# A change to a kernel

A Trainium2 kernel in raw Bass. Each change is traced through the code before it is run; then its result is given, and at the end why.

## The inputs

From the reference program:

~~~python
D_MODEL = 2048
BATCH = 1
SEQ = 256
DEPTH = 2
FFN_HIDDEN = ((8 * D_MODEL + 3 * 256 - 1) // (3 * 256)) * 256
SC_WIDTH = D_MODEL // 2
SC_KERNEL = 3
DN_HEADS = 8
DN_HEAD_DIM = 128
DN_WIDTH = DN_HEADS * DN_HEAD_DIM
DN_CONV = 4
DN_CHUNK = 64
HY_WIDTHS = [SC_WIDTH, SC_WIDTH, SC_WIDTH, 3 * DN_WIDTH, DN_WIDTH, DN_HEADS, DN_HEADS]
HY_COLS = sum(HY_WIDTHS)
NSA_HEADS = 16
NSA_KV_HEADS = 4
NSA_HEAD_DIM = 128
NSA_KV_WIDTH = NSA_KV_HEADS * NSA_HEAD_DIM
CMP_BLOCK = 32
CMP_STRIDE = 16
CMP_HIDDEN = 2 * NSA_HEAD_DIM
SEL_BLOCK = 64
N_SELECT = 16
WINDOW = 512
SEL_Q_BLOCK = 16
WIN_Q_BLOCK = 128
NSA_WIDTHS = [NSA_HEADS * NSA_HEAD_DIM] + [NSA_KV_WIDTH] * 6 + [3 * NSA_HEADS]
NSA_COLS = sum(NSA_WIDTHS)
ATTN_SCALE = NSA_HEAD_DIM ** -0.5
ROPE_THETA = 10000.0
LN_EPS = 1e-5
NORM_EPS = 1e-6
NEG_INF = -1e30
DEEPNORM_ALPHA = (2 * DEPTH) ** 0.25
DEEPNORM_BETA = (8 * DEPTH) ** -0.25
N_EVEN = (DEPTH + 1) // 2
N_ODD = DEPTH // 2
~~~

The reference program's inputs, by name, type and shape:

~~~text
x: float32 [1, 256, 2048]
positions: int32 [1, 256]
ln_mix_g: float32 [2, 2048]
ln_mix_b: float32 [2, 2048]
ln_ffn_g: float32 [2, 2048]
ln_ffn_b: float32 [2, 2048]
ffn_w_in: float32 [2, 2048, 11264]
ffn_w_out: float32 [2, 5632, 2048]
hy_w_in: float32 [1, 2048, 7184]
sc_conv_w: float32 [1, 3, 1024]
dn_conv_w: float32 [1, 4, 3072]
dn_a_log: float32 [1, 8]
dn_dt_bias: float32 [1, 8]
dn_norm_w: float32 [1, 128]
hy_w_out: float32 [1, 2048, 2048]
nsa_w_in: float32 [1, 2048, 5168]
cmp_pos_k: float32 [1, 32, 128]
cmp_w1_k: float32 [1, 4096, 256]
cmp_w2_k: float32 [1, 256, 128]
cmp_pos_v: float32 [1, 32, 128]
cmp_w1_v: float32 [1, 4096, 256]
cmp_w2_v: float32 [1, 256, 128]
nsa_w_out: float32 [1, 2048, 2048]
~~~

## The kernel

This version passes the check below. Parts that the changes do not touch are left out, as marked.

~~~python
from contextlib import ExitStack
import numpy as np
import concourse.bass as bass
from concourse import mybir
F32 = mybir.dt.float32
F32R = mybir.dt.float32r
I32 = mybir.dt.int32
ALU = mybir.AluOpType
ACT = mybir.ActivationFunctionType
AX = mybir.AxisListType
ds = bass.ds
P = 128
D = 2048
KT = D // P
SEQ = 256
NT = SEQ // P
DEPTH = 2
FFN = ((8 * D + 3 * 256 - 1) // (3 * 256)) * 256
FT = FFN // P
CH = 512
SC = D // 2
SCK, DNK = 3, 4
DNH = 8
NH, NG = 16, 4
HPG = NH // NG
DH = 128
CMPB, STRIDE = 32, 16
NCMP = SEQ // STRIDE - CMPB // STRIDE + 1
NCG = NCMP * NG
CMPH = 2 * DH
ALPHA = (2 * DEPTH) ** 0.25
LN_EPS, NORM_EPS = 1e-5, 1e-6
NEG = -1e30
SCALE = DH ** -0.5
TWO_PI_1 = 6.28125
TWO_PI_2 = float(np.float32(2 * np.pi - 6.28125))
TWO_PI_3 = float(2 * np.pi - 6.28125 - TWO_PI_2)
# ... lines 38 to 46 stand in the diff
def at(c, i=None, per=0):
    return c if i is None else i * per + c
class Plan:
    def __init__(self):
        self.slab, self.chunk = {}, {}
        s = c = 0
        for name, slabs, chunks in (
            ("qkv", 24, 6), ("ba", 1, 1), ("sc", 24, 6), ("z0", 4, 1), ("z1", 4, 1), ("out0", 16, 0),
            ("ffn0", 88, 22), ("fout0", FT, 0),
            ("vs", 4, 1), ("kc", 4, 1), ("vc", 4, 1), ("gates", 1, 1), ("w1k", 4, 1), ("kvk", 4, 1), ("w1v", 4, 1), ("kv", 8, 2),
            ("q", 16, 4), ("out1", 16, 0),
            ("ffn1", 88, 22), ("fout1", FT, 0),
        ):
            self.slab[name], self.chunk[name] = s, c
            s, c = s + slabs, c + chunks
def trunk(nc, x_in, positions, ln_mix_g, ln_mix_b, ln_ffn_g, ln_ffn_b, ffn_w_in, ffn_w_out,
          hy_w_in, sc_conv_w, dn_conv_w, dn_a_log, dn_dt_bias, dn_norm_w, hy_w_out,
          nsa_w_in, cmp_pos_k, cmp_w1_k, cmp_w2_k, cmp_pos_v, cmp_w1_v, cmp_w2_v, nsa_w_out,
          inv_freq, ln_by_feature, end_positions, x_by_feature, gc_rows, beta_rows, out, stop=None):
    plan = Plan()
    S, C = plan.slab, plan.chunk
    ctx = ExitStack()
    with ctx:
        def sem(name):
            return ctx.enter_context(nc.semaphore(name))
        place = [16512]
        def sb(name, shape, dt=F32, offset=None):
            size = 4 * int(np.prod(shape[1:]))
            if offset is None:
                offset = place[0]
                place[0] += (size + 31) // 32 * 32
            return nc.alloc_sbuf_tensor_at(name, shape, dt, offset=offset)
        raw = sb("raw", [P, RAW_SLOTS, 2048])
# ... lines 80 to 161 left out
        ksT = part(2 * NG * SEQ, "p (b h t) -> p b h t", b=2, h=NG)
        gates_out = ksT[:, 0, 0, :]
        vs = part(2 * NT * 512, "p (b t n) -> p b t n", b=2, t=NT)
        kcT = part(2 * NG * SEQ, "p (b h t) -> p b h t", b=2, h=NG)
# ... lines 166 to 169 left out
        used += NG * DH
# ... lines 171 to 192 left out
        v_cmp = sb("v_cmp", [P, NG * DH], F32R, offset=big_at + 4 * 10944)
# ... lines 194 to 201 left out
        def unit_no(g, t, b, k=0):
            return 8 * g + 3 * t + (1 if b is None else 2 + (t + 1) * b + k)
        def scaled_no(g, t, b):
            return 3 * (2 * g + t) + (1 if b is None else 2 + b)
# ... lines 206 to 215 left out
        def wide(c):
            return *pair(c), bank[4 + 2 * (c % 2)], bank[5 + 2 * (c % 2)]
        halves_staged = sem("halves_staged")
        slab_in = [sem(f"slab_in{n}") for n in range(RAW_SLOTS)]
        first_in = [sem(f"first_in{n}") for n in range(RAW_SLOTS)]
        tile_w_in = [sem(f"tile_w_in{k}") for k in range(FINE)]
# ... lines 222 to 276 left out
        for g in range(NG):
# ... lines 278 to 281 left out
            if g < NG - 1:
                uses([("q", 2 * g + 2 + a) for a in range(2)])
            uses([("ao", g, 1)])
            if g < NG - 1:
# ... lines 286 to 297 left out
        OUTER = (("out0", KT), ("fout0", FT), ("out1", KT), ("fout1", FT))
        TAIL = 3
        FIRST = D // 2 - D // 8
        EARLY = {"out0": KT // 2, "out1": KT - HPG}
# ... lines 302 to 309 left out
        for (name, kts), slots in zip(OUTER, SPARES):
            for p, k in enumerate(slots):
                if k is not None:
# ... lines 313 to 322 left out
        PAIRS = FFN // CH
# ... lines 324 to 348 left out
        hands([("blocks", b) for b in range(2)] + [("keys",)] + [("rope", b) for b in ("ks", "kw", *range(NG))])
# ... lines 350 to 356 left out
        for g in range(NG):
            told([("scores", g, 1, b) for b in range(3)])
            if g < NG - 1:
                told([("rope", g + 1)] + [("scores", g + 1, 0, b) for b in range(3)])
        def exps_done(g, t, b):
            return 21 + 3 * (2 * g + t) + b + 1
        @block.sync
        def _(sp):
            def slab(s, src, view, i=None, per=0):
                if s >= RAW_SLOTS:
                    sp.wait_ge(w_lo_ready, at(2 * (s - RAW_SLOTS) + 2, i, 2 * per))
                sp.dma_start(view(raw[:, s % RAW_SLOTS, :]), src).then_inc(slab_in[s % RAW_SLOTS], 16)
            def as_in(v):
                return v.rearrange("p (k n) -> p k n", k=4)
            def cols(w, quad, col):
                return w[quad * 512:(quad + 1) * 512, col].rearrange("(k p) n -> p k n", p=P)
            def small(name, w):
                lo = w.shape[-1] - P
                slab(S[name], w[:, lo:lo + P].rearrange("(k p) n -> p k n", p=P),
                     lambda v: v.rearrange("p (k n) -> p k n", k=KT))
            def chunk(s, w, col, i=None, per=0):
                for quad in range(4):
                    slab(s + quad, cols(w, quad, col), as_in, i, per)
            def outer(name, w, n):
                with sp.Fori(0, n // 4) as i:
                    for j in range(4):
                        slab(S[name] + j, w[ds(i * 512 + j * P, P), :], lambda v: v, i, 4)
            def ffn(name, layer):
                w = ffn_w_in[layer]
                for j in range(2):
                    chunk(S[name] + 4 * j, w, slice(j * FFN, j * FFN + CH))
                with sp.Fori(0, 5) as i:
                    for n in range(4):
                        chunk(S[name] + 8 + 4 * n, w, ds(i * 2 * CH + (n // 2 + 1) * CH + (n % 2) * FFN, CH), i, 16)
# ... lines 391 to 398 stand in the diff
                if p >= X_BY_ACT:
                    sp.dma_start(yt[:, v, :], x_by_feature[:, v, :]).then_inc(xt_in[p], 16)
                sp.dma_start(as_in(raw[:, quad, :])[:, 2 * hf:2 * hf + 2, :], cols(w, quad, slice(3 * SC, 3 * SC + CH))[:, 2 * hf:2 * hf + 2, :])\
                  .then_inc((slab_in if hf else first_in)[quad], 16)
            chunk(S["qkv"] + 4, w, slice(3 * SC + CH, 3 * SC + 2 * CH))
            with sp.Fori(0, 2) as i:
                for j in range(2):
                    chunk(S["qkv"] + 8 + 4 * j, w, ds(i * 2 * CH + 3 * SC + (2 + j) * CH, CH), i, 8)
            small("ba", w)
            for j in range(2):
                for n, lo in enumerate((SC, 2 * SC, 0)):
                    chunk(S["sc"] + 12 * j + 4 * n, w, slice(lo + j * CH, lo + (j + 1) * CH))
            for j in range(2):
                chunk(S["z0"] + 4 * j, w, slice(6144 + j * CH, 6144 + (j + 1) * CH))
            def early_outer(name, w):
                for col in range(2):
                    for k in range(0, EARLY[name], 2):
                        slab(S[name] + (EARLY[name] * col + k) // 2,
                             w[k * P:(k + 2) * P, col * 1024:(col + 1) * 1024].rearrange("(k p) n -> p k n", p=P),
                             lambda v: v.rearrange("p (k n) -> p k n", k=2))
                for k in range(EARLY[name], KT):
                    slab(S[name] + k, w[k * P:(k + 1) * P, :], lambda v: v)
            early_outer("out0", hy_w_out[0])
            ffn("ffn0", 0)
            if stop != "l0":
                w = nsa_w_in[0]
                chunk(S["vs"], w, slice(3072 + CH, 3072 + 2 * CH))
                for b, name in enumerate(("kc", "vc")):
                    chunk(S[name], w, slice(2048 + b * CH, 2048 + (b + 1) * CH))
                small("gates", w)
                for name, w1, rest in (("w1k", cmp_w1_k, ((S["kvk"], 0),)), ("w1v", cmp_w1_v, ((S["kv"], 2), (S["kv"] + 4, 3)))):
                    for q in range(4):
                        slab(S[name] + q, w1[0][q * 1024:(q + 1) * 1024, :].rearrange("(l p) n -> p l n", p=P),
                             lambda v: v.rearrange("p (l n) -> p l n", l=8))
                    for s, col in rest:
                        chunk(s, w, slice(3072 + col * CH, 3072 + (col + 1) * CH))
                for j in range(4):
                    chunk(S["q"] + 4 * j, w, slice(j * CH, (j + 1) * CH))
                early_outer("out1", nsa_w_out[0])
                ffn("ffn1", 1)
            pieces = [(0, slice(0, FIRST), out_ready, 1), (0, slice(FIRST, D), out_by_pool, 1)]
            pieces += [(1, slice(c * CH, (c + 1) * CH), out_ready, 2 + c) for c in range(4)]
            for t, col, by, n in pieces:
                sp.wait_ge(by, n)
                sp.dma_start(out[0, t * P:(t + 1) * P, col], x[:, t, col]).then_inc(out_done, 16)
            sp.wait_ge(out_done, 16 * len(pieces))
        @block.gpsimd
        def _(pool):
# ... lines 447 to 453 left out
            def select(ap, pattern, base, mult, fill):
                own(pool.affine_select(out=ap, in_=ap, pattern=pattern, compare_op=ALU.is_ge, fill=fill,
                                       base=base, channel_multiplier=mult))
            own(pool.memset(ident[:, :], 0.0))
            pool.affine_select(out=ident[:, :], in_=ident[:, :], pattern=[[-1, P]], compare_op=ALU.not_equal, fill=1.0,
# ... lines 459 to 503 left out
            if stop != "l0":
                for t in range(NT):
                    for m, v, fill in ((neg_cmp, 0.0, NEG), (ok_cmp, 1.0, 0.0)):
                        own(pool.memset(m[:, t, :], v))
                        select(m[:, t, :], [[-STRIDE, NCMP]], t * P - (CMPB - 1), 1, fill)
                for m, n in ((pick_blocks, NCG), (pick_gates, 3 * NH)):
                    own(pool.memset(m[:, :], 0.0))
                    for base in (0, -n):
                        own(pool.affine_select(out=m[:, :], in_=m[:, :], pattern=[[-1, n]], compare_op=ALU.not_equal, fill=1.0,
# ... lines 513 to 536 left out
        A0 = {"out0": 0, "fout0": KT, "out1": KT + FT, "fout1": 2 * KT + FT}
        all_split = {2 * (S["out0"] + KT) - 6: A0["out0"] + KT, 2 * (S["fout0"] + FT) + 2: A0["fout0"] + 40, 2 * (S["out1"] + KT) - 1: A0["out1"] + KT}
        def half_of(h):
            return raw[:, h // 2 % RAW_SLOTS, h % 2 * 1024:h % 2 * 1024 + 1024]
        def outer_src(name):
            return hT if name[0] == "f" else qT if name == "out1" else yt
        @block.scalar
        def _(act):
            h_next = [0]
            def halves(count, i=None, per=0):
                for _ in range(count):
                    h = h_next[0]
                    if h >= 2 * total_slabs:
                        return
                    if h < 2 * RAW_SLOTS:
                        act.wait_ge((slab_in if h % 2 else first_in)[h // 2], 16)
                    elif h % 2 == 0:
                        act.wait_ge(slab_in[h // 2 % RAW_SLOTS], at(16 * (h // 2 // RAW_SLOTS + 1), i, 2 * per))
                    if before_in_slot[h] is not None:
                        act.wait_ge(half_used, at(before_in_slot[h] + 1, i, per))
                    if h in all_split:
                        act.wait_ge(a_lo_ready, all_split[h])
                    if h in gates_halves:
                        src = half_of(h).rearrange("p (k n) -> p k n", n=P)[:, :, P - N_GATES:]
                        act.activation(gates_of(h)[:, :, 0:N_GATES], src, ACT.Copy).then_inc(w_hi_ready, 1)
                    else:
                        act.activation(weights_of(h)[0], half_of(h), ACT.Copy).then_inc(w_hi_ready, 1)
                    h_next[0] += 1
# ... lines 565 to 571 left out
            def early_split(name, kt):
                act.wait_ge(half_used, 2 * S[name])
                if name == "out1":
                    for t in range(NT):
                        wait_sp_read(act, ("ao", kt // HPG, t))
                act.activation(xt_hi[:, kt, :], outer_src(name)[:, kt, :], ACT.Copy).then_inc(a_hi_ready, 1)
            def late_halves(name, n):
                for kt in range(EARLY[name]):
                    if kt < n - EARLY[name]:
                        early_split(name, EARLY[name] + kt)
# ... lines 582 to 584 left out
            def outer(name, n):
                src = outer_src(name)
                def split(kt, i=None):
                    act.wait_ge(half_used, at(2 * (S[name] + kt) - 6, i, 8))
                    col = kt if i is None else ds(i * 4 + kt, 1)
                    s_ = src[:, col, :]
                    act.activation(a_hi[:, kt % 4, :], s_, ACT.Copy).then_inc(a_hi_ready, 1)
                def quad(kt, i=None):
                    for j in range(4):
                        if kt + j + 2 < n:
                            split(kt + j + 2, i)
                        halves(2 if kt + j < n - 2 or i is not None else 0, i, 8)
# ... lines 597 to 647 left out
                turned_hi(n, 1, 0)
                turned_hi(n, 1, 1)
                turned_y(n, 1, 3)
                turned_hi(n, 1, 2)
                turned_hi(n, 1, 3)
            def ffn(layer):
                c0 = C[f"ffn{layer}"]
                def gate(c, n, i=None):
                    b = chunk_in(c, i, 2)
                    if n:
                        act.wait_ge(pair_free[(c - 1) % 2], at((c - 1) // 2 + 1, i, 2))
                    for t in range(NT):
                        ins = act.activation(sg[:, t, :], b[t][:, :], ACT.Silu)
                    ins.then_inc(pair_free[c % 2], 1)
                halves(3)
                gate(c0, 0)
                halves(8)
                def body(i):
                    for n in range(2):
                        halves(8, i, 32)
                        gate(c0 + 2 + 2 * n, 1 + n, i)
                        halves(8, i, 32)
                loop_over(4, 32, body)
                for n in range(PAIRS - 2, PAIRS):
                    halves(8)
                    gate(c0 + 2 * n, n)
                    halves(8 if n < PAIRS - 1 else 6)
                outer(f"fout{layer}", FT)
            def last_cols(name, n):
                return sp_bank(name)[:, 0:SEQ].rearrange("p (t m) -> p t m", t=NT)[:, :, P - n:]
            for p in range(X_BY_ACT):
                v = slice(2 * p, 2 * p + 2)
# ... lines 680 to 686 stand in the diff
                    act.activation(xt_hi[:, k:k + 2, :], yt[:, k:k + 2, :], ACT.Copy).then_inc(xt_hi_ready, 1)
            h_next[0] = FINE // 2
            halves(1)
            for p in range(FINE // 2, 8):
                act.wait_ge(xt_in[p], 16)
                act.activation(xt_hi[:, 2 * p:2 * p + 2, :], yt[:, 2 * p:2 * p + 2, :], ACT.Copy).then_inc(xt_hi_ready, 1)
                if p < 7:
                    halves(1)
            def qkv_turn(k, i=None):
                for j in range(2):
                    halves(LEAD if k + j == 0 else 8, i, 16)
                    c = C["qkv"] + 2 * k + j
                    chunk_in(c, i, 1)
                    b = wide(c)
                    act.wait_ge(stage_free, at(2 * k + j + 1, i, 2))
                    for f in range(4):
                        ins = act.activation(conv_in[:, j, f, :], b[f][:, 0:SEQ], ACT.Copy)
                    ins.then_inc(halves_staged, 1)
            qkv_turn(0)
            loop_over(2, 16, lambda i: qkv_turn(1, i))
            halves(2)
            act.activation(ba_out, chunk_in(C["ba"])[0][:, 0:SEQ], ACT.Copy).then_inc(pair_free[C["ba"] % 2], 1)
            n_from = [0]
            def done(ins):
                n_from[0] += 1
                ins.then_inc(from_act, 1)
            def square(u):
                act.activation(norm_sq, qkvT[:, 2 * u:2 * u + 2, :].rearrange("p f (a t) -> p (f a) t", a=2),
                               ACT.Square).then_inc(act_done, 1)
            def norm(u):
                wait_sp(act, ("norm", u))
                if u:
# ... lines 719 to 799 left out
            for n in range(len(BLOCKS)):
                for t, hh in units:
                    if n == len(BLOCKS) - 1:
# ... lines 803 to 806 left out
                        continue
# ... lines 808 to 821 left out
            for kt in range(EARLY["out0"]):
                early_split("out0", kt)
# ... lines 824 to 874 left out
            def keys_or_values(n, c):
                chunk_in(c)
                for f, b in enumerate(wide(c)):
# ... lines 878 to 923 left out
            keep_values(1, C["kv"] + 1)
            def exps(g, t, parts):
                kn = (t + 1) * P
                nmax, sums = softmax_row(t, 0), softmax_row(t, 1)
                for n in parts:
                    act.wait_ge(for_act, FA[("scores", g, t, n)])
                    v = sc_buf[t][n - 1][:, 0:HPG * kn].rearrange("p (h n) -> p h n", h=HPG) if n else sc_cmp[t]
                    for h in range(HPG):
                        ins = act.activation(v[:, h, :], v[:, h, :], ACT.Exp, bias=nmax[:, 4 * n + h:4 * n + h + 1],
                                             accum_out=sums[:, 4 * n + h:4 * n + h + 1])
                    done(ins)
            def values_hi(g):
                act.activation(v_split[:, 0, :, :, :], vs[:, :, :, g * DH:(g + 1) * DH], ACT.Copy).then_inc(v_hi_ready, 1)
            def compressed_hi(g, t):
                name = ("cT", g, t)
                wait_sp(act, name)
                for rows in (slice(0, NCMP), ROW_V):
                    ins = act.activation(p_cmp[rows, :], sp_bank(name)[0:NCMP, :], ACT.Copy)
                ins.then_inc(p_hi_ready, 1)
            def branch_hi(g, t, b):
                for k in range(t + 1):
                    name = ("pT", g, t, b, k)
                    wait_sp(act, name)
                    act.activation(p_slots[2 * b + k][0], sp_bank(name)[:, :], ACT.Copy).then_inc(p_hi_ready, 1)
            def heads_out(g, t):
                put(("ao", g, t), qT[:, 4 * g:4 * g + 4, t * P:(t + 1) * P])
            halves(8)
            rope_stage(C["q"], 25)
            halves(3)
            c = C["kv"] + 1
            act.wait_ge(pair_free[c % 2], c // 2 + 1)
            values_hi(0)
# ... lines 956 to 964 stand in the diff
                for b in range(2):
                    branch_hi(g, 0, b)
                exps(g, 1, (2,))
                halves(2)
                heads_out(g, 0)
                if g == NG - 1:
                    for kt in range(8, EARLY["out1"]):
                        early_split("out1", kt)
# ... lines 973 to 981 stand in the diff
                if g == NG - 2:
                    for kt in range(2, 8):
                        early_split("out1", kt)
# ... lines 985 to 990 stand in the diff
            ln(2)
            ffn(1)
            root(3, 0)
            act.wait_ge(nmr_ready, NT * 3 + 1)
            v = x[:, 0, FIRST:]
            act.activation(v, v, ACT.Identity, bias=nmr[:, 0:1], scale=rstd[:, 0:1]).then_inc(x_normed, 1)
            root(3, 1)
        @block.vector
        def _(dv):
            h_next = [0]
            n_own, n_pe, n_act = [0], [0], [0]
            def own(ins, i=None, per=0):
                n_own[0] += 1
                ins.then_inc(dve, 1)
                dv.wait_ge(dve, at(n_own[0], i, per))
            def to_act(ins):
                n_act[0] += 1
                ins.then_inc(for_act, 1)
            marks = [0]
            def mark():
                marks[0] += 1
                return dv.memset(sm[:, 0, marks[0] % 16:marks[0] % 16 + 1], 0.0)
            def to_pe(ins, name):
                n_pe[0] += 1
                assert FP[name] == n_pe[0]
                ins.then_inc(for_pe, 1)
            def halves(count, i=None, per=0):
                for _ in range(count):
                    h = h_next[0]
                    if h >= 2 * total_slabs:
                        return
                    hi, lo = weights_of(h)
                    src = half_of(h)
                    if h in gates_halves:
                        src = src.rearrange("p (k n) -> p k n", n=P)[:, :, P - N_GATES:]
                        hi, lo = (gates_of(h)[:, :, n * N_GATES:(n + 1) * N_GATES] for n in range(2))
                    dv.wait_ge(w_hi_ready, at(h + 1, i, per))
                    dv.tensor_tensor(lo, src, hi.bitcast(F32), ALU.subtract).then_inc(w_lo_ready, 1)
                    h_next[0] += 1
# ... lines 1030 to 1041 left out
            def chunk_joined(c, n, dst, i=None, per=0):
                dv.wait_ge(halves_staged, at(n, i, 2 * per))
                for f, b in enumerate(wide(c)):
# ... lines 1045 to 1051 left out
            def early_split(name, kt):
                dv.wait_ge(a_hi_ready, A0[name] + kt + 1)
                dv.tensor_tensor(xt_lo[:, kt, :], outer_src(name)[:, kt, :], xt_hi[:, kt, :].bitcast(F32), ALU.subtract)\
                  .then_inc(a_lo_ready, 1)
            def late_halves(name, n):
                for kt in range(EARLY[name]):
                    if kt < n - EARLY[name]:
                        early_split(name, EARLY[name] + kt)
# ... lines 1060 to 1062 left out
            def outer(name, n, between, turn):
                src = outer_src(name)
                def split(kt, i=None):
                    dv.wait_ge(a_hi_ready, at(A0[name] + kt + 1, i, 4))
                    col = kt if i is None else ds(i * 4 + kt, 1)
# ... lines 1068 to 1070 left out
                def quad(kt, i=None, turn=None):
                    for j in range(4):
                        if kt + j + 2 < n:
                            split(kt + j + 2, i)
                        for k in range(2 if kt + j < n - 2 or i is not None else 0):
# ... lines 1076 to 1086 left out
            def moments(n, t, c):
                if 4 * t + c < 7:
                    dv.wait_ge(bank_whole, 7 * n + 4 * t + c + 1)
                else:
                    dv.wait_ge(half_used, 2 * (S[("out0", "fout0", "out1", "fout1")[n]] + (FT if n % 2 else KT)))
                v = x[:, t, c * CH:(c + 1) * CH]
# ... lines 1093 to 1160 left out
            def last_ln(n):
# ... lines 1162 to 1168 left out
                pieces = [x[:, 1, c * CH:(c + 1) * CH] for c in range(4)]
                def centred(c):
                    own(dv.scalar_tensor_tensor(pieces[c], pieces[c], mv[:, 1, 0:1], gb[:, 0, c * CH:(c + 1) * CH], ALU.subtract, ALU.mult))
                centred(0)
                inverse(n, 1)
                for c in range(4):
                    dv.scalar_tensor_tensor(pieces[c], pieces[c], rstd[:, 1:2], gb[:, 1, c * CH:(c + 1) * CH], ALU.mult, ALU.add)\
# ... lines 1176 to 1219 left out
            for k in range(FINE):
                cols = slice(k % 2 * CH, (k % 2 + 1) * CH)
# ... lines 1222 to 1229 left out
            h_next[0] = FINE // 2
            halves(1)
            for p in range(FINE // 2, 8):
# ... lines 1233 to 1256 left out
            def qkv_turn(k, i=None):
                for j in range(2):
# ... lines 1259 to 1261 left out
                    def w(f, tap):
                        n = 32 * k + 16 * j + 4 * f + tap
                        return misc_w[:, n:n + 1] if i is None else misc_w[:, ds(i * 32 + n, 1)]
                    f0 = 8 * k + 4 * j
                    conv(qkvT[:, f0:f0 + 4, :] if i is None else qkvT[:, ds(i * 8 + f0, 4), :], conv_in[:, j, :, :], w, DNK, i, 6, 16, (0, 1, 2))
# ... lines 1267 to 1395 left out
            for n in range(len(BLOCKS)):
# ... lines 1397 to 1399 left out
                for t, hh in units:
                    Dt, AT, E, T, X, G = tiles_of(t, hh)
                    wait_sp(dv, ("x", t, n, hh))
                    if n == len(BLOCKS) - 1:
                        corner = X[0:H, :, H:]
                        sp_out(dv.tensor_tensor(corner, corner, in_halves(sp_bank(("x", t, n, hh)))[0:H], ALU.subtract), ("x", t, n, hh))
                        continue
# ... lines 1407 to 1413 left out
            for kt in range(3):
                early_split("out0", kt)
# ... lines 1416 to 1420 left out
            early_split("out0", 3)
# ... lines 1422 to 1439 left out
            for kt in range(4, EARLY["out0"]):
                early_split("out0", kt)
# ... lines 1442 to 1497 left out
            def block_sum(b, hf):
                lo = slice(16 * hf, 16 * hf + 16)
                for g in range(NG):
# ... lines 1501 to 1608 left out
                                     gate_v[:, t, 4 * g:4 * g + 4, :].rearrange("p h b -> p b h"), ALU.mult))
            def scaled(g, t):
                kn, cf = (t + 1) * P, softmax_row(t, 2)
                masked(g, t)
                weights(g, t)
                dv.tensor_tensor(sc_cmp[t], sc_cmp[t], over(cf[:, 0:4], NCMP), ALU.mult).then_inc(p_scaled, 1)
                for b in range(2):
                    v = sc_buf[t][b][:, 0:HPG * kn].rearrange("p (h n) -> p h n", h=HPG)
                    dv.tensor_tensor(v, v, over(cf[:, 4 + 4 * b:8 + 4 * b], kn), ALU.mult).then_inc(p_scaled, 1)
            def values_lo(g):
                dv.wait_ge(v_hi_ready, g + 2)
                dv.tensor_tensor(v_split[:, 1, :, :, :], vs[:, :, :, g * DH:(g + 1) * DH], v_split[:, 0, :, :, :].bitcast(F32), ALU.subtract).then_inc(v_lo_ready, 1)
            def lo_out(ins, name):
                ins.then_inc(sp_free[K[name] % 4], 1)
            def compressed_lo(g, t):
                name = ("cT", g, t)
                dv.wait_ge(p_hi_ready, unit_no(g, t, None))
                lo_out(dv.tensor_tensor(p_cmp[ROW_P, :], sp_bank(name)[0:NCMP, :], p_cmp[0:NCMP, :].bitcast(F32), ALU.subtract), name)
            def branch_lo(g, t, b):
                for k in range(t + 1):
                    name = ("pT", g, t, b, k)
                    hi, lo = p_slots[2 * b + k]
                    dv.wait_ge(p_hi_ready, unit_no(g, t, b, k))
                    lo_out(dv.tensor_tensor(lo, sp_bank(name)[:, :], hi.bitcast(F32), ALU.subtract), name)
            halves(8)
            rope(C["q"])
            def turned_q(g):
                put_T(K[("q", 2 * g)], lambda a: qT[:, 4 * g + 2 * a:4 * g + 2 * a + 2, :])
            halves(3)
            turned_q(0)
            scores(0, 0)
            scaled(0, 0)
# ... lines 1641 to 1660 stand in the diff
                branch_lo(g, 1, 0)
                halves(1)
                branch_lo(g, 1, 1)
                if g < NG - 1:
                    turned_q(g + 1)
                if g == NG - 2:
                    for kt in range(2, 8):
                        early_split("out1", kt)
# ... lines 1669 to 1674 stand in the diff
            mark().then_inc(gb_free, 1)
            late_halves("out1", KT)
            ln(2)
            ffn(1)
            last_ln(3)
        @block.tensor
        def _(pe):
            n_pe = [0]
            def sp_use(name, i=None, per=0):
                k = K[name]
                if k >= 4:
                    pe.wait_ge(sp_free[k % 4], at(k // 4, i, per // 4))
                return bank[4 + k % 4]
            def sp_done(ins, name):
                ins.then_inc(sp_ready[K[name] % 4], 1)
            def handed(name):
                pe.wait_ge(for_pe, FP[name])
            def used(ins, h=None):
                ins.then_inc(half_used, 1)
            def passes(dst, l_hi, l_lo, r_hi, r_lo, start, stop, shared=False):
                pe.matmul(dst, l_hi, r_hi, start=start, stop=False, skip_group_check=shared)
                pe.matmul(dst, l_hi, r_lo, start=False, stop=False, skip_group_check=shared)
                return pe.matmul(dst, l_lo, r_hi, start=False, stop=stop, skip_group_check=shared)
            def half_in_wide(s, quad, hf, b, i=None, per=0):
                h = 2 * (s + quad) + hf
                pe.wait_ge(w_lo_ready, at(h + 1, i, 2 * per))
                hi, lo = weights_of(h)
                for kk in range(2):
                    kt = 4 * quad + 2 * hf + kk
                    for f in range(4):
                        v = slice(kk * CH + f * P, kk * CH + (f + 1) * P)
                        pe.matmul(b[f][:, :], hi[:, v], xt_both[:, kt, :, :], start=kt == 0, stop=False, skip_group_check=True)
                        ins = pe.matmul(b[f][:, 0:SEQ], lo[:, v], xt_hi[:, kt, :], start=False, stop=kt == KT - 1, skip_group_check=True)
                used(ins)
            def wide_chunk(s, c, i=None, per=0, m=None):
# ... lines 1710 to 1720 stand in the diff
            def half_in_chunk(s, quad, hf, b, by_token, i=None, per=0):
                h = 2 * (s + quad) + hf
                pe.wait_ge(w_lo_ready, at(h + 1, i, 2 * per))
                for kk in range(2):
                    kt = 4 * quad + 2 * hf + kk
                    cols = slice(kk * CH, (kk + 1) * CH)
                    hi, lo = (w[:, cols] for w in weights_of(h))
                    if by_token:
                        for t in range(NT):
                            v = slice(t * P, (t + 1) * P)
                            ins = passes(b[t][:, :], xt_hi[:, kt, v], xt_lo[:, kt, v], hi, lo, kt == 0, kt == KT - 1)
                    else:
                        for f in range(4):
                            v = slice(f * P, (f + 1) * P)
                            ins = passes(b[f // 2][:, f % 2 * SEQ:(f % 2 + 1) * SEQ], hi[:, v], lo[:, v],
                                         xt_hi[:, kt, :], xt_lo[:, kt, :], kt == 0 and f % 2 == 0, kt == KT - 1, True)
                used(ins)
            def first_tile(k, b):
                hi, lo = (w[:, k % 2 * CH:(k % 2 + 1) * CH] for w in weights_of(k // 2))
                odd = k % 2
                pe.wait_ge(w_hi_ready if odd else tile_hi, k // 2 + 1)
                pe.wait_ge(xt_hi_ready, k // 2 + 1)
                for n, (w, x_, ready) in enumerate(((hi, xt_hi, None), (lo, xt_hi, (w_lo_ready if odd else tile_lo, k // 2 + 1)),
                                     (hi, xt_lo, (xt_lo_ready, k // 2 + 1)))):
                    if ready:
                        pe.wait_ge(*ready)
                    for f in range(4):
                        ins = pe.matmul(b[f][:, n // 2 * SEQ:(n // 2 + 1) * SEQ], w[:, f * P:(f + 1) * P], x_[:, k, :],
                                        start=k == 0 and not ready, stop=False, skip_group_check=True)
                if odd:
                    used(ins)
            def slab_in_chunk(s, quad, b, by_token, i, per, m, after):
                for hf in range(2):
                    if m is not None:
# ... lines 1755 to 1814 left out
            def outer(name, n):
# ... lines 1816 to 1818 left out
                for hf, t in ((0, 0), (1, 0), (1, 1), (0, 1)):
# ... lines 1820 to 1824 left out
                    for cc in range(2):
                        w = [part_[:, cc * CH:(cc + 1) * CH] for part_ in weights_of(h)]
# ... lines 1827 to 1839 left out
            def outer_tile(name, norm, kt, tokens, i=None):
                pe.wait_ge(a_lo_ready, at(A0[name] + kt + 1, i, 4))
                hi, lo = act_tile(name, kt)
                for hf in range(2):
                    h = 2 * (S[name] + kt) + hf
                    pe.wait_ge(w_lo_ready, at(h + 1, i, 8))
                    for cc in range(2):
                        for t in tokens:
                            v = slice(t * P, (t + 1) * P)
                            w = [part_[:, cc * CH:(cc + 1) * CH] for part_ in weights_of(h)]
# ... lines 1850 to 1852 left out
            def outer_tail(name, norm, n):
                h0 = 2 * (S[name] + n - 2)
                for t in range(NT):
                    v = slice(t * P, (t + 1) * P)
                    outer_tile(name, norm, n - TAIL, [t])
                    for c in range(4):
                        hf, cols = c // 2, slice(c % 2 * CH, (c % 2 + 1) * CH)
# ... lines 1860 to 1887 left out
            def head(n):
                s, b = S[HEAD[n]], pair(C[HEAD[n]])
                def tokens_of(t, quad):
                    pe.wait_ge(xt_lo_ready, 8 + turn_no(n, t, quad))
                    for hf in range(2):
                        h = 2 * (s + quad) + hf
                        pe.wait_ge(w_lo_ready, h + 1)
                        for kk in range(2):
                            kt, v = 4 * quad + 2 * hf + kk, slice(t * P, (t + 1) * P)
                            w = [part_[:, kk * CH:(kk + 1) * CH] for part_ in weights_of(h)]
# ... lines 1898 to 1916 left out
            chunks_before = {"out0": C["ffn0"], "fout0": C["vs"], "out1": C["ffn1"], "fout1": C["fout1"]}
            pe.wait_ge(ident_ready, 1)
            for _ in range(WARM):
# ... lines 1920 to 1991 left out
            for n in range(len(BLOCKS)):
                for t, hh in units:
# ... lines 1994 to 1998 left out
                    if n == len(BLOCKS) - 1:
                        corner(("g", t, n, hh), lambda h: AT[0:H, h, H:], lambda h: T[0:H, h, 0:H], slice(H, P))
                        continue
# ... lines 2002 to 2005 left out
                for t, hh in units:
# ... lines 2007 to 2010 left out
                    if n == len(BLOCKS) - 1:
                        corner(("x", t, n, hh), lambda h: G[H:, h, 0:H], lambda h: X[H:, h, H:], slice(0, H))
                        continue
                    by_head(("x", t, n, hh), lambda h: G[:, h, :], lambda h: X[:, h, :])
                if n < len(BLOCKS) - 1:
                    z_halves(1)
                    for t, hh in units:
                        X = tiles_of(t, hh)[4]
                        wait_sp_read(pe, ("x", t, n, hh))
                        if n == len(BLOCKS) - 2:
# ... lines 2021 to 2024 left out
                            continue
# ... lines 2026 to 2028 left out
            def out_halves(count, norm=0, name="out0"):
                for _ in range(count):
# ... lines 2031 to 2035 left out
                    for t, cc in ((1, 0), (1, 1), (0, 0), (0, 1)) if on_small else ((0, 0), (1, 0), (0, 1), (1, 1)):
# ... lines 2037 to 2039 left out
                        w = [part_[:, cc * CH:(cc + 1) * CH] for part_ in weights_of(h)]
# ... lines 2041 to 2112 left out
            def values_cmp():
# ... lines 2114 to 2116 left out
                for g in range(NG):
# ... lines 2118 to 2177 left out
                kn = (t + 1) * P
                pe.wait_ge(p_scaled, scaled_no(g, t, b))
                p_ = sc_buf[t][b][:, 0:HPG * kn].rearrange("p (h n) -> p h n", h=HPG)
                for k in range(t + 1):
                    transposes(("pT", g, t, b, k), [p_[:, h, k * P:(k + 1) * P] for h in range(HPG)])
            def outputs(g, t):
                name = ("ao", g, t)
                wait_sp_read(pe, ("cT", g, t))
                b_ = sp_use(name)
                pe.matmul(b_[:, :], v_cmp[ROW_BOTH, g * DH:(g + 1) * DH], p_cmp[ROW_BOTH, :], start=True, stop=False)
                pe.wait_ge(v_lo_ready, g + 1)
                for b in range(2):
                    for k in range(t + 1):
                        wait_sp_read(pe, ("pT", g, t, b, k))
                        ins = passes(b_[:, :], v_split[:, 0, b, k, :], v_split[:, 1, b, k, :], *p_slots[2 * b + k], False, b == 1 and k == t)
                sp_done(ins, name)
            def queries(g):
                handed(("rope", g))
                heads_T([("q", 2 * g + a) for a in range(2)])
            n_q = [8]
            def fill(count):
                for _ in range(count):
                    if n_q[0] < 8 * NG:
                        j, m = divmod(n_q[0], 8)
                        c = C["q"] + j
                        if m == 0:
                            pe.wait_ge(pair_free[c % 2], c // 2)
                        half_in_chunk(S["q"] + 4 * j, m // 2, m % 2, pair(c), True)
                        n_q[0] += 1
                    else:
                        if n_out[0] == 0:
                            for c in (C["q"] + NG - 2, C["q"] + NG - 1):
# ... lines 2210 to 2216 stand in the diff
            fill(1)
            for g in range(NG):
                scores(g, 1)
                fill(1)
                compressed_T(g, 0)
                for b in range(2):
# ... lines 2223 to 2240 stand in the diff
            late_outer("out1", KT, 2)
            ffn(1)
_INS = ['x', 'positions', 'ln_mix_g', 'ln_mix_b', 'ln_ffn_g', 'ln_ffn_b', 'ffn_w_in', 'ffn_w_out',
        'hy_w_in', 'sc_conv_w', 'dn_conv_w', 'dn_a_log', 'dn_dt_bias', 'dn_norm_w', 'hy_w_out',
        'nsa_w_in', 'cmp_pos_k', 'cmp_w1_k', 'cmp_w2_k', 'cmp_pos_v', 'cmp_w1_v', 'cmp_w2_v', 'nsa_w_out']
def kernel(**inputs):
    import concourse.bacc as bacc
    from concourse.bass_utils import run_bass_kernel_spmd as run
    nc = bacc.Bacc("TRN2", target_bir_lowering=False, num_devices=1)
    arrays, args = {}, []
    def give(name, a):
        a = np.ascontiguousarray(a)
        arrays[name] = a
        args.append(nc.dram_tensor(name, a.shape, mybir.dt.from_np(a.dtype), kind="ExternalInput").ap())
    def by_feature(a):
        a = np.asarray(a)
        return a.reshape(a.shape[0], -1, P).transpose(2, 1, 0)
    laid = dict(inputs)
    for name in ("sc_conv_w", "dn_conv_w"):
        laid[name] = by_feature(inputs[name][0]).reshape(P, -1)
    for name in ("cmp_pos_k", "cmp_pos_v"):
        laid[name] = np.asarray(inputs[name])[0].T
    for name in _INS:
        give(f"in_{name}_dram", laid[name])
    half = DH // 2
    give("inv_freq_dram", np.power(np.float32(10000.0), -np.arange(half, dtype=np.float32) / half).astype(np.float32))
    norms = [(inputs[f"ln_{k}_g"][i], inputs[f"ln_{k}_b"][i]) for i in range(DEPTH) for k in ("mix", "ffn")]
    give("ln_by_feature_dram", np.stack([np.stack([np.asarray(v).reshape(KT, P).T for v in n], 1) for n in norms], 1))
    give("end_positions_dram", np.tile(np.asarray(inputs["positions"])[0, CMPB - 1::STRIDE], NG).reshape(NCG, 1))
    give("x_by_feature_dram", by_feature(np.asarray(inputs["x"])[0]))
    for name in ("gc_rows_dram", "beta_rows_dram"):
        args.append(nc.dram_tensor(name, (NT * DNH, P), F32, kind="Internal").ap())
# ... lines 2273 to 2276 left out
~~~

## The check

Each version is built for the chip and then run in the instruction-level simulator with its race detector on. The run must end, and the outputs must be finite and agree with the reference within bounds. A version can fail by a data race, a semaphore race, a deadlock, NaN or inf, wrong values, a read of memory that it has not written, or a refusal by the build. The simulator fills memory that was never written with NaN and refuses most reads of bytes that still belong to an earlier tile.

## Change 1, to the kernel above

~~~diff
--- before.py
+++ after.py
@@ -38,9 +38,9 @@
 PI = 3.1415925
 ROUND = 1.5 * 2.0 ** 23
 RAW_SLOTS, HL_SLOTS = 4, 4
-FINE = 4
+FINE = 6
 X_BY_ACT = 4
-WARM = 8
+WARM = 15
 STOP = None
 BASE = 16
 BLOCKS = (16, 32, 64)
@@ -391,8 +391,8 @@
                 outer("fout" + name[-1], ffn_w_out[layer], FT)
             w = hy_w_in[0]
             for k in range(FINE):
-                sp.dma_start(raw[:, 0, k * CH:(k + 1) * CH], w[k * P:(k + 1) * P, 3 * SC:3 * SC + CH])\
-                  .then_inc(slab_in[0] if k == FINE - 1 else tile_w_in[k], 16)
+                sp.dma_start(raw[:, k // 4, k % 4 * CH:(k % 4 + 1) * CH], w[k * P:(k + 1) * P, 3 * SC:3 * SC + CH])\
+                  .then_inc(slab_in[0] if k == 3 else tile_w_in[k], 16)
             for p in range(FINE // 2, 8):
                 quad, hf = divmod(p, 2)
                 v = slice(2 * p, 2 * p + 2)
@@ -680,7 +680,7 @@
                 act.dma_start(yt[:, v, :], x_by_feature[:, v, :]).then_inc(xt_in[p], 16)
             for k in range(FINE):
                 cols = slice(k % 2 * CH, (k % 2 + 1) * CH)
-                act.wait_ge(slab_in[0] if k == FINE - 1 else tile_w_in[k], 16)
+                act.wait_ge(slab_in[0] if k == 3 else tile_w_in[k], 16)
                 act.activation(weights_of(k // 2)[0][:, cols], half_of(k // 2)[:, cols], ACT.Copy).then_inc(w_hi_ready if k % 2 else tile_hi, 1)
                 if k % 2 == 0:
                     act.wait_ge(xt_in[k // 2], 16)
@@ -956,9 +956,6 @@
             exps(0, 0, range(3))
             halves(1)
             for g in range(NG):
-                if g:
-                    heads_out(g - 1, 1)
-                    values_hi(g)
                 exps(g, 1, (0, 1))
                 halves(1)
                 compressed_hi(g, 0)
@@ -973,9 +970,9 @@
                 if g == NG - 2:
                     for kt in range(2):
                         early_split("out1", kt)
+                compressed_hi(g, 1)
                 if g < NG - 1:
                     rope_stage(C["q"] + g + 1, FA[("rope", g)])
-                compressed_hi(g, 1)
                 branch_hi(g, 1, 0)
                 halves(1)
                 branch_hi(g, 1, 1)
@@ -985,6 +982,8 @@
                 halves(2)
                 if g < NG - 1:
                     exps(g + 1, 0, range(3))
+                    heads_out(g, 1)
+                    values_hi(g + 1)
                 halves(2)
             heads_out(NG - 1, 1)
             late_halves("out1", KT)
@@ -1641,20 +1640,19 @@
             halves(1)
             for g in range(NG):
                 scores(g, 1)
-                halves(2)
+                halves(1)
                 values_lo(g)
                 compressed_lo(g, 0)
                 for b in range(2):
                     branch_lo(g, 0, b)
                 scaled(g, 1)
-                halves(1)
                 if g == NG - 1:
                     for kt in range(8, EARLY["out1"]):
                         early_split("out1", kt)
                 if g == NG - 2:
                     for kt in range(2):
                         early_split("out1", kt)
-                halves(1)
+                halves(2)
                 compressed_lo(g, 1)
                 if g < NG - 1:
                     rope(C["q"] + g + 1)
@@ -1669,6 +1667,8 @@
                 halves(1)
                 if g < NG - 1:
                     scores(g + 1, 0)
+                halves(1)
+                if g < NG - 1:
                     scaled(g + 1, 0)
                 halves(2)
             wait_sp(dv, ("ao", NG - 1, 1))
@@ -1710,11 +1710,11 @@
                 if c >= 2:
                     pe.wait_ge(pair_free[c % 2], at(c // 2, i, per // 2))
                 for quad in range(4):
-                    if m is not None and quad == 0:
-                        for k in range(FINE):
-                            first_tile(k, wide(c))
-                        continue
                     for hf in range(2):
+                        if m is not None and 2 * quad + hf < FINE // 2:
+                            for k in range(4 * quad + 2 * hf, 4 * quad + 2 * hf + 2):
+                                first_tile(k, wide(c))
+                            continue
                         if m is not None:
                             pe.wait_ge(xt_lo_ready, 2 * quad + hf + 1)
                         half_in_wide(s, quad, hf, wide(c), i, 4 * per)
@@ -2210,7 +2210,7 @@
                                 pe.wait_ge(pair_free[c % 2], c // 2 + 1)
                         out_halves(1, 2, "out1")
             n_out[0] = 0
-            fill(2)
+            fill(3)
             queries(0)
             fill(1)
             scores(0, 0)
@@ -2223,18 +2223,18 @@
                     branch_T(g, 0, b)
                 fill(1)
                 outputs(g, 0)
-                fill(2)
+                fill(1)
                 compressed_T(g, 1)
                 branch_T(g, 1, 0)
                 fill(1)
                 branch_T(g, 1, 1)
-                fill(1)
+                fill(2)
                 if g < NG - 1:
                     queries(g + 1)
                 outputs(g, 1)
                 if g < NG - 1:
                     scores(g + 1, 0)
-                fill(2)
+                fill(2 if g < NG - 1 else 1)
             for name in (("pT", NG - 1, 1, 0, 1), ("pT", NG - 1, 1, 1, 0), ("pT", NG - 1, 1, 1, 1), ("ao", NG - 1, 1)):
                 wait_sp_read(pe, name)
             out_halves(EARLY["out1"], 2, "out1")
~~~

### Trace

1. Hunks in order.
- Constants: FINE 4 to 6 (sizes `tile_w_in`, first-tile loops), WARM 8 to 15.
- Sync: first-tile loads spread over raw slots 0 and 1; `slab_in[0]` tied to k == 3.
- Scalar first tiles: same semaphore choice.
- Scalar, NSA loop: `heads_out`/`values_hi` move from the top of g+1 to the end of g, ahead of the last `halves(2)`; `compressed_hi(g, 1)` moves ahead of `rope_stage`.
- Vector, NSA loop: `halves` become 1, then 2 after the early splits, with 1 before `scaled(g + 1, 0)`.
- Tensor `wide_chunk`: six first tiles by half rather than by quad.
- Tensor: `fill` counts redistributed.

2. Loads. k = 0..3 write slot 0, and k = 4, 5 write `raw[:, 1, 0:1024]`. The coarse loop starts at p = 3: quad 1, hf 1, columns 1024:2048 of slot 1, incrementing `slab_in[1]`. Does anything still wait on `first_in[1]`? `halves` would for h = 2, but `h_next[0] = FINE // 2` is 3, so h = 3 waits `slab_in[1]`. Tiles 4 and 5 increment `tile_w_in[4]` and `[5]`, which Scalar waits on. No wait is orphaned.

3. Scalar counts at the start. Odd k give `w_hi_ready` 1, 2, 3; even k give `tile_hi` 1, 2, 3 and `xt_hi_ready` 1, 2, 3. Then h = 3, and p = 3..6 add h = 4..7, so `h_next` ends at 8 as before; `xt_hi_ready` ends at 8. x for p = 3 comes from Scalar (`X_BY_ACT` = 4). The counts close.

4. `wide_chunk`. `2 * quad + hf < 3` selects (0,0), (0,1), (1,0), hence k = 0..5. Then (1,1) runs `half_in_wide` with kt = 6, 7 after `xt_lo_ready` >= 4. Only k = 0, n = 0 has start set. The Trainium skill's PSUM page says a `first_mm` matmul clears the whole bank's bits in the quadrants it writes, so the `SEQ:` columns are overwritten at first touch and later added to. `used` fires at k = 1, 3, 5, three increments for three halves. Vector lines 1222-1229 are left out, but their loop is over FINE.

5. Slot reuse: slab 5 goes to slot 1 and waits `w_lo_ready` >= 4, so halves 2 and 3 are split by then. This closes. More warm matmuls only lengthen a loop.

6. Scalar moves. `values_hi(g + 1)` overwrites `v_split[:, 0]`, which `outputs(g, 1)` reads; `heads_out(g, 1)` directly before it consumes ("ao", g, 1), produced after those matmuls. `compressed_hi(g, 1)` overwrites `p_cmp`, which `outputs(g, 0)` reads; `wait_sp` on ("cT", g, 1) covers it, since Tensor issues `compressed_T(g, 1)` after those matmuls and the skill's TensorE page has matmuls completing in program order. Both close.

7. Totals. Scalar halves per g: 1+2+1+2+2 = 8, unchanged. Vector: old 2+1+1+1+1+2 = 8, new 1+2+1+1+1+2 = 8. Tensor fills: old 2+1+1 = 4 before the loop and 8 in each of four trips, 36. New 3+1+1 = 5, then 8, 8, 8, 7, again 36. Totals agree; placement remains.

8. Fill placement. `n_q` runs from 8 to 32, so fills 1..24 are q halves and fill 25 onward calls `out_halves(1, 2, "out1")`. Before trip g, 5 + 8g fills are issued.
- g = 0: 6, 7, 8 before `compressed_T(0, 1)`, so q chunk 1 is whole before `rope_stage` needs it.
- g = 2 begins with 21: 22 after `scores`, 23 after the `branch_T` pair, 24 after `outputs(2, 0)`. All q halves are then issued, so Scalar's `early_split("out1", 0..1)`, waiting `half_used >= 2 * S["out1"]`, can be met provided Vector has split enough halves. Vector's lead entering q is set partly by left-out lines; a rough guess suggests about 6, where 3 would suffice.

9. Continuing g = 2. Fill 25 after `branch_T(2, 1, 0)` is out1 half 0. `fill(2)` after `branch_T(2, 1, 1)` gives fills 26 and 27, out1 halves 1 and 2, and only then comes `queries(3)`. Which kt does half 2 need? `early_outer` puts rows `k * P:(k + 2) * P` in one slab as two 1024-column halves: half 0 is kt 0, half 1 is kt 1, half 2 is kt 2.

10. Who makes kt 2 of out1's left operand? On Vector, `early_split("out1", kt)` for kt 0, 1 runs before `compressed_lo(2, 1)`. kt 2..7 runs after:
`branch_lo(g, 1, 1)`
`if g < NG - 1: turned_q(g + 1)`
`if g == NG - 2: for kt in range(2, 8): early_split("out1", kt)`.
So `xt_lo[:, 2, :]` follows `turned_q(3)`, whose `put_T(K[("q", 6)], ...)` takes the transposes that Tensor makes in `queries(3)`.

11. Could `queries(3)` already have run? Tensor's queue has `fill(2)` ahead of it. The second of those two halves needs kt 2 split; the split is queued on Vector behind `turned_q(3)`; that needs `queries(3)`, queued on Tensor behind the fill. A cycle.

12. Resolution against the old counts: 4 + 16 + 1 + 1 + 2 + 1 + 1 = 26 fills before `queries(3)`, so out1 halves 0 and 1 only, kt 0 and 1, exactly the `range(2)` split early. The new count is 27. The old fit was exact and the new one passes it by one half.

13. Does `out_halves` wait on the split? Lines 2031-2035 are left out. `outer_tile` shows the pattern, `pe.wait_ge(a_lo_ready, ...kt + 1...)`, and Vector increments `a_lo_ready` per early split. With such a wait Tensor stops for ever; without it the matmul would read `xt_hi` unordered with Scalar's write. The existing design, with splits staged ahead of fills, points to the wait.

14. Weighing: start-up, Scalar moves and totals close. The third out1 half ahead of `queries(3)` in trip g = 2 closes a Tensor–Vector cycle on every schedule, as both queues are in order. The forecast is a deadlock, with an unordered access as the lesser alternative.

Verdict before the run: it deadlocks (chance of passing: 5 in 100).

### Result

The version deadlocked.

~~~text
DeadlockException: Deadlock detected!
simulate(): machine quiescent with 30 timeline(s) still parked — deadlock:
  core 0 I-1015: parked on SemWait { wait: SyncWait { sync_type: semaphore, id: 181, ant_name: Some("gb_free"), wait_mode: sem_ge_imm, wait_value: Some(3), wait_reg: None }, receive_overhead_ns: 8 }
  core 0 I-13243: parked on SemWait { wait: SyncWait { sync_type: semaphore, id: 126, ant_name: Some("a_lo_ready"), wait_mode: sem_ge_imm, wait_value: Some(63), wait_reg: None }, receive_overhead_ns: 12 }
  core 0 I-2784: parked on SemWait { wait: SyncWait { sync_type: semaphore, id: 178, ant_name: Some("for_act"), wait_mode: sem_ge_imm, wait_value: Some(48), wait_reg: None }, receive_overhead_ns: 8 }
  core 0 I-6200: parked on SemWait { wait: SyncWait { sync_type: semaphore, id: 132, ant_name: Some("sp_ready3"), wait_mode: sem_ge_imm, wait_value: Some(37), wait_reg: None }, receive_overhead_ns: 7 }
[cut]
~~~

## Trying a fix

Steps 9 to 12 found it. I-13243's `a_lo_ready` 63 is A0["out1"] = 16 + 44 = 60, plus kt 2 plus 1: the third out1 half. The list is cut. One fill must follow `queries(g + 1)`; moving it keeps every engine's totals.

~~~diff
--- before.py
+++ after.py
@@ -2229,7 +2229,8 @@
                 fill(1)
                 branch_T(g, 1, 1)
-                fill(2)
+                fill(1)
                 if g < NG - 1:
                     queries(g + 1)
+                fill(1)
                 outputs(g, 1)
                 if g < NG - 1:
~~~

Only 26 fills now precede `queries(3)`, using kt 0 and 1. Fill 27 comes after it, so `turned_q(3)` and the split of kt 2 can finish first, and neither needs `outputs(2, 1)`. The total stays 36. Trip 3 needs kt 8 to 10 after their early splits. The risks are a left-out wait between the queries and the outputs, or a race in the moved Scalar calls that the stop hid; both look small. Chance of passing: 84 in 100.

The patched version passed the check.

The run confirms a cure: the cycle is gone and no second fault shows; the patched version was not run on a chip. The patch gives up one fill ahead of `queries(g + 1)`. "One fill must follow `queries(g + 1)`" is too strong: splitting kt 2 before `turned_q(g + 1)` on Vector is another way; Scalar's split of kt 2 already stands right after `branch_hi(g, 1, 1)`. "Trip 3 needs kt 8 to 10" omits kt 11, which fill 36 uses.

## Why change 1 failed

An in-order queue must not wait for an operand whose production stands, on another engine, behind a handshake that the first queue answers only later. The rule comes from the code's waits and in-order queues. The old fill counts protected these lines: they reached only the kt 0 and 1 that are split early. A chip would hang too: the Trainium skill's page on debugging hangs names unsatisfiable semaphore waits as a cause.

The trace in hindsight. The forecast was right, and steps 9 to 12 decided it; they hold on recount. Step 13 rested on left-out lines of `out_halves`, and the message settles it: the wait on `a_lo_ready` exists, so the alternative of an unordered read falls away. Steps 10 and 11 also rest on left-out lines, those of `put_T` and `heads_T`; that the version passes once the fill stands behind `queries(g + 1)` bears their reading out. Step 8's "suggests about 6" for Vector's lead was a guess that the verdict did not need; the lead entering q is 3. The start-up and Scalar moves that steps 2 to 6 closed are kept in the patched version.

To carry over. When work that fills gaps on one in-order queue is moved earlier, count which item now comes before each handshake, and check that the engine producing its operand does not queue that production behind the same handshake.
